# A change to a kernel

A Trainium2 kernel in Tile. Each change is traced through the code before it is run; then its result is given, and at the end why.

## The inputs

From the reference program:

~~~python
D_MODEL = 1024
BATCH = 1
SEQ = 256
DEPTH = 2
CHUNK = 64
Q_BLOCK = 128
EPS = 1e-6
NEG = -1e30
FOX_HEADS = 4
FOX_DIM = 64
DIFF_HEADS = 4
DIFF_QK = 64
DIFF_V = 2 * DIFF_QK
MLA_HEADS = 4
MLA_NOPE = 64
MLA_ROPE = 32
MLA_V = 64
MLA_Q_RANK = 256
MLA_KV_RANK = 128
ROPE_THETA = 10000.0
D_FF = 2816
CONV_W = 3
MIX_WIDTH = FOX_HEADS * FOX_DIM + DIFF_HEADS * DIFF_V + MLA_HEADS * MLA_V
IN_SIZES = (FOX_HEADS * FOX_DIM, FOX_HEADS * FOX_DIM, FOX_HEADS * FOX_DIM, FOX_HEADS,
            DIFF_HEADS * 2 * DIFF_QK, DIFF_HEADS * 2 * DIFF_QK, DIFF_HEADS * DIFF_V,
            MLA_Q_RANK, MLA_KV_RANK, MLA_ROPE)
IN_COLS = sum(IN_SIZES)
RET_HEAD_DIM = 128
RET_WIDTH = D_MODEL // 2
RET_HEADS = RET_WIDTH // RET_HEAD_DIM
HGRN_HEAD_DIM = 128
HGRN_WIDTH = D_MODEL - RET_WIDTH
HGRN_HEADS = HGRN_WIDTH // HGRN_HEAD_DIM
MIX_WIDTH_2 = RET_WIDTH + HGRN_WIDTH
IN_WIDTHS = [RET_WIDTH] * 4 + [HGRN_WIDTH] * 5
IN_COLS_2 = sum(IN_WIDTHS)
RET_CHUNK = 128
HGRN_CHUNK = 64
def setup_inputs(seed=0):
    out = dict(first_inputs(seed))
    for name, value in second_inputs(seed + 1).items():
        if name != "x":
            out[name + "_2"] = value
    return out
def setup_inputs(seed=0):
    import zlib
    import numpy as np
    out = dict(_drawn_inputs(seed))
    spreads = {}
    factors = {'q_norm_g': 8.0,
     'kv_norm_g': 6.026,
     'ret_norm_g_2': 3.542,
     'hgrn_norm_g_2': 3.692,
     'lower_bounds_2': 5.873,
     'norm2_g_2': 2.732,
     'final_norm_g_2': 2.824}
    for name, (base, spread) in spreads.items():
        noise = np.random.default_rng([zlib.crc32(name.encode()), seed]).standard_normal(out[name].shape)
        drawn = base * np.exp(spread * noise) if base else spread * noise
        out[name] = __import__('jax').numpy.asarray(drawn.astype(out[name].dtype))
    for name, factor in factors.items():
        out[name] = (out[name] * factor).astype(out[name].dtype)
    return out
~~~

## The kernel

This version passes the check below. Parts that the changes do not touch are left out, as marked.

~~~python
import math
from contextlib import ExitStack
import numpy as np
import concourse.bass as bass
import concourse.tile as tile
from concourse import mybir
from concourse._compat import with_exitstack
F32 = mybir.dt.float32
F32R = mybir.dt.float32r
U8 = mybir.dt.uint8
AF = mybir.ActivationFunctionType
OP = mybir.AluOpType
AX = mybir.AxisListType
PSUM = bass.MemoryType.PSUM
T = 256
D = 1024
KD = D // 128
DFF = 2816
NEG = -1e30
EPS = 1e-6
BIG = 3.0e38
FENCE = (1, 4)
R_LN1, R_LN2, R_DIFF, R_QN, R_KVN = 0, 16, 32, 34, 38
R_N1, R_N2, R_RET, R_HGRN, R_LB = 40, 56, 72, 80, 88
N_ROWS = 96
def host_constants():
    f = np.float32
    c = {}
    p = np.arange(128)
    t = np.arange(T)
    c["ident"] = np.eye(128, dtype=f)
    c["tri"] = np.stack([(p[:, None] + 128 * m <= t[None, :]) for m in range(2)], 1).astype(f)
    qi = np.concatenate([np.broadcast_to(p[:, None], (128, 128)),
                         np.broadcast_to(128 + p[:, None], (128, 256))], 1)
    ki = np.concatenate([np.broadcast_to(np.arange(128)[None], (128, 128)),
                         np.broadcast_to(t[None], (128, 256))], 1)
    c["fmask"] = np.where(ki <= qi, 0.0, NEG).astype(f)
    cm = (ki // 64) <= (qi // 64)
    c["cmask"] = np.where(cm, 0.0, NEG).astype(f)
    slopes = (2.0 ** (-8.0 * np.arange(1, 5, dtype=f) / 4)).astype(f)
    dist = np.abs(qi - ki).astype(f)
    c["alibi"] = np.stack([np.where(cm, -slopes[h] * dist, f(NEG)) for h in range(4)], 1).astype(f)
    inv = (1.0 / (10000.0 ** (np.arange(16, dtype=f) / 16))).astype(f)
    ang = (t.astype(f)[:, None] * inv[None]).astype(f)
    cos, sin = np.cos(ang).astype(f), np.sin(ang).astype(f)
    rp = np.concatenate([cos, cos, -sin, sin], 1).reshape(2, 128, 64).transpose(1, 0, 2)
    c["rope_a"] = np.stack([rp, rp * f(96.0 ** -0.5)], 1).astype(f)
    inv = (10000.0 ** (-np.arange(64, dtype=np.float64) / 64)).astype(f)
    ang = (t.astype(f)[None, :] * inv[p % 64][:, None]).astype(f).astype(np.float64)
    sgn = np.where(p < 64, -1.0, 1.0)[:, None]
    c["rope_b"] = np.stack([np.cos(ang), np.sin(ang) * sgn], 1).astype(f)
    c["perm"] = (p[:, None] == (p[None, :] + 64) % 128).astype(f)
    lg = np.log1p(-(2.0 ** (-5.0 - np.arange(4))))
    e = np.abs(np.arange(384)[None, :] - 128 - p[:, None])
    c["decay"] = np.stack([np.exp(lg[h] * e) * 128.0 ** -0.5 for h in range(4)], 1).astype(f)
    c["level"] = np.stack([(p[:, None] // (2 * h) == p[None, :] // (2 * h)) & (p[:, None] // h != p[None, :] // h)
                           for h in (1, 2, 4, 8, 16, 32, 64)], 1).astype(f)
    c["iota32"] = np.broadcast_to(np.arange(32, dtype=f), (128, 32))
    return {k: np.ascontiguousarray(v) for k, v in c.items()}
def halves(n=2):
    return [(slice(i * 128, i * 128 + 128)) for i in range(n)]
def interleave(dense, chain):
    active, step, ready = [], 0, None
    chain = list(chain)
    if dense:
        ready = dense[0][0](0)
    while step < len(dense) or active or chain:
        active = [g() for n, g in chain if n == step] + active
        chain = [(n, g) for n, g in chain if n > step]
        active = [g for g in active if next(g, StopIteration) is not StopIteration]
        if step < len(dense):
            now = ready
            if step + 1 < len(dense):
                ready = dense[step + 1][0](step + 1)
            dense[step][1](now)
        step += 1
class Net:
    def __init__(self, ctx, tc, a):
        self.ctx, self.tc, self.nc, self.a = ctx, tc, tc.nc, a
        self.C = self.pool(ctx, "consts")
        self.S = self.pool(ctx, "small", 8)
        self.pa = self.pool(ctx, "pacc", 4, space=PSUM)
        self.pm = self.pool(ctx, "pmm", 4, space=PSUM)
        self.n = 0
    def pool(self, ctx, name, bufs=1, **kw):
        return ctx.enter_context(self.tc.tile_pool(name=name, bufs=bufs, reuse_waits="tile", **kw))
    def nm(self, s):
        self.n += 1
        return f"{s}_{self.n}"
    def til(self, P, shape, tag, bufs=1, dt=F32):
        return P.tile(shape, dt, tag=tag, name=self.nm(tag), bufs=bufs)
    def acc(self):
        return self.pa.tile([128, 512], F32, tag="acc", name=self.nm("acc"))
    def mm(self):
        return self.pm.tile([128, 512], F32, tag="mm", name=self.nm("mm"))
    def small(self, n, tag="sm"):
        return self.S.tile([128, n], F32, tag=f"{tag}{n}", name=self.nm("sm"))
    def col(self, r):
        return self.pc[:, r:r + 1]
    def ring(self, ctx, name, size, **kw):
        self.RAW, self.ring_size, self.ring_next = self.pool(ctx, name, **kw), size, 0
    def raw(self, src, kc, n):
        t = self.RAW.tile([128, kc, n], F32, tag=f"raw{self.ring_next % self.ring_size}", name=self.nm("raw"))
        self.ring_next += 1
        self.nc.sync.dma_start(t, src)
        return t
    def split_w(self, src, kc, n, step=0, P=None):
        raw = self.raw(src, kc, n)
        with ExitStack() as st:
            if FENCE[0] <= step < FENCE[1]:
                for ins in self.fence:
                    st.enter_context(self.tc.issue_after(ins))
            return self.split_parts(raw, kc, n, P)
    def split_parts(self, raw, kc, n, P):
# ... lines 115 to 117 left out
        def part(j):
            if P is not None:
                return self.til(P, [128, u, n], "w", 8, F32R)
            self.w_next += 1
            return self.W.tile([128, u, n], F32R, tag=f"w{self.w_next % self.w_size}", name=self.nm("w" + j))
        for i in range(2):
            h, l = part("h"), part("l")
            r = raw[:, i * u:i * u + u]
            nc.scalar.copy(h, r)
            nc.vector.tensor_sub(l, r, h.bitcast(F32))
            parts.append((h, l))
        return lambda k: (parts[k // u][0][:, k % u], parts[k // u][1][:, k % u])
    def split_x(self, h, l, src, scale=None):
        nc = self.nc
        if scale is None:
            nc.scalar.copy(h, src)
            nc.vector.tensor_sub(l, src, h.bitcast(F32))
        else:
            nc.scalar.activation(h, src, AF.Copy, scale=scale)
            nc.vector.scalar_tensor_tensor(l, src, scale, h.bitcast(F32), OP.mult, OP.subtract)
    def mm_T(self, out, w, ft, x, kc=8):
        nc = self.nc
        for k in range(kc):
            wh, wl = w(k)
            xh, xl = x(k)
            a, b = wh[:, ft * 128:ft * 128 + 128], wl[:, ft * 128:ft * 128 + 128]
            nc.tensor.matmul(out, lhsT=a, rhs=xh, start=k == 0, stop=False)
            nc.tensor.matmul(out, lhsT=a, rhs=xl, start=False, stop=False)
            nc.tensor.matmul(out, lhsT=b, rhs=xh, start=False, stop=k == kc - 1)
    def mm_tok(self, out, x, m, w, c0, n, start, stop):
        nc = self.nc
        (wh, wl), (xh, xl) = w, x
        a, b = xh[:, m * 128:m * 128 + 128], xl[:, m * 128:m * 128 + 128]
        nc.tensor.matmul(out, lhsT=a, rhs=wh[:, c0:c0 + n], start=start, stop=False)
        nc.tensor.matmul(out, lhsT=a, rhs=wl[:, c0:c0 + n], start=False, stop=False)
        nc.tensor.matmul(out, lhsT=b, rhs=wh[:, c0:c0 + n], start=False, stop=stop)
    def item_T(self, w_in, c0, X, done):
        def run(w):
            ps = self.acc()
            for ft in range(2):
                self.mm_T(ps[:, ft * T:ft * T + T], w, ft, X)
            done(ps)
        return [(lambda step: self.split_w(w_in[:, c0:c0 + 256].rearrange("(k p) c -> p k c", p=128), 8, 256, step),
                 run)]
    def items_tok(self, w_in, c0, n, X, done, whole=False):
        acc = []
        def weights(kk, step):
            return self.split_w(w_in[kk * 512:kk * 512 + 512, c0:c0 + n].rearrange("(k p) c -> p k c", p=128), 4, n,
                                step)
        def item(kk):
            def run(w):
                if kk == 0:
                    acc.extend(self.acc() for m in range(2))
                for k in range(4):
                    for m in range(2):
                        self.mm_tok(acc[m][:, :n], X(kk * 4 + k), m, w(k), 0, n, kk + k == 0, kk * 4 + k == 7)
                if kk == 1:
                    done(acc)
            return (lambda step: weights(kk, step), run)
        def run_whole(ws):
            acc.extend(self.acc() for m in range(2))
            for m in range(2):
                for k in range(8):
                    self.mm_tok(acc[m][:, :n], X(k), m, ws[k // 4](k % 4), 0, n, k == 0, k == 7)
            done(acc)
        return [(lambda step: [weights(kk, step) for kk in range(2)], run_whole)] if whole else [item(0), item(1)]
    def rpow(self, ms, k):
        r = self.small(k)
        self.nc.gpsimd.tensor_tensor(r, ms, self.mhalf[:, :k], OP.pow)
        return r
    def token_ms(self, src, junk):
        nc = self.nc
        ss = self.small(2, "ss")
        for n in range(2):
            nc.scalar.activation(junk(n), src[:, n * 512:n * 512 + 512], AF.Square, scale=D ** -0.5,
                                 accum_out=ss[:, n:n + 1])
        ms = self.small(1)
        nc.vector.tensor_scalar(ms, ss[:, 0:1], ss[:, 1:2], None, OP.add)
        return ms
    def token_rstd(self, src, junk):
        ms = self.token_ms(src, junk)
        self.nc.vector.tensor_scalar(ms, ms, EPS, None, OP.add)
        return self.rpow(ms, 1)
    def gain(self, g):
        t = self.G.tile([128, D], F32, tag="g", name=self.nm("gain"), bufs=2)
        self.nc.gpsimd.dma_start(t, bass.AP(tensor=g.tensor, offset=g.offset, ap=[[0, 128], [1, D]]))
        return t
    def norm_T(self, P, g, before=None):
        nc = self.nc
        N = [slice(n * 512, n * 512 + 512) for n in range(2)]
        gb = self.gain(before) if before is not None else None
        g = self.gain(g)
        xs = self.til(P, [128, 2, D], "xs")
        xh = self.til(P, [128, KD, T], "xh", dt=F32R)
        xl = self.til(P, [128, KD, T], "xl", dt=F32R)
        for m in range(2):
            x = self.x[:, m]
            if gb is None:
                r = self.token_rstd(x, lambda n: xs[:, m, N[n]])
                for c in N:
                    nc.vector.scalar_tensor_tensor(xs[:, m, c], x[:, c], r, g[:, c], OP.mult, OP.mult)
            else:
                r1 = self.token_rstd(x, lambda n: self.mm())
                for c in N:
                    nc.vector.tensor_mul(xs[:, m, c], x[:, c], gb[:, c])
                ms = self.token_ms(xs[:, m], lambda n: self.mm())
                nc.vector.tensor_scalar(ms, ms, r1, r1, OP.mult, OP.mult)
                nc.vector.tensor_scalar(ms, ms, EPS, None, OP.add)
                r = self.rpow(ms, 1)
                nc.vector.tensor_mul(r, r, r1)
                for c in N:
                    nc.scalar.activation(x[:, c], xs[:, m, c], AF.Copy, scale=r1)
                    nc.vector.scalar_tensor_tensor(xs[:, m, c], xs[:, m, c], r, g[:, c], OP.mult, OP.mult)
            for kk in range(2):
                ps = self.mm()
                for j in range(4):
                    k = kk * 4 + j
                    nc.tensor.transpose(ps[:, j * 128:j * 128 + 128], xs[:, m, k * 128:k * 128 + 128], self.ident)
                h, l = (z[:, kk * 4:kk * 4 + 4, m * 128:m * 128 + 128] for z in (xh, xl))
                pv = ps.rearrange("p (j t) -> p j t", j=4)
                self.fence = [nc.scalar.copy(h, pv).ins, nc.vector.tensor_sub(l, pv, h.bitcast(F32)).ins]
        return lambda k: (xh[:, k], xl[:, k])
    def setup(self):
        nc, a, C = self.nc, self.a, self.C
        self.x = C.tile([128, 2, D], F32, name="x_res")
        for m in range(2):
            nc.sync.dma_start(self.x[:, m], a["x"][0, m * 128:m * 128 + 128, :])
        self.ident = C.tile([128, 128], F32, name="ident")
        nc.sync.dma_start(self.ident, a["ident"])
        self.mhalf = C.tile([128, 8], F32, name="mhalf")
        nc.vector.memset(self.mhalf, -0.5)
        self.pc = C.tile([128, N_ROWS], F32, name="pcols")
        with ExitStack() as st:
            R = self.pool(st, "rows")
            rows = R.tile([N_ROWS, 128], F32, name="rows")
            for j, (nme, r) in enumerate((("ln1_g", R_LN1), ("ln2_g", R_LN2), ("diff_norm_g", R_DIFF),
                                          ("q_norm_g", R_QN), ("kv_norm_g", R_KVN), ("norm1_g_2", R_N1),
                                          ("norm2_g_2", R_N2), ("ret_norm_g_2", R_RET), ("hgrn_norm_g_2", R_HGRN),
                                          ("lower_bounds_2", R_LB))):
                s = a[nme].rearrange("l (k p) -> (l k) p", p=128)
                (nc.scalar if j % 2 else nc.sync).dma_start(rows[r:r + s.shape[0]], s)
            ps = self.mm()
            nc.tensor.transpose(ps[:, :N_ROWS], rows, self.ident[:N_ROWS, :N_ROWS])
            nc.vector.tensor_copy(self.pc, ps[:, :N_ROWS])
    def const(self, P, name, shape, dt=F32):
        t = P.tile(shape, dt, name=f"c_{name}")
        self.nc.sync.dma_start(t, self.a[name])
        return t
    def setup_a(self, P):
# ... lines 267 to 273 left out
        lam = P.tile([128, 2, 4, 64], F32, name="lam_in")
        for j, nme in enumerate(("lam_q1", "lam_k1", "lam_q2", "lam_k2")):
            s = a[nme]
            q.dma_start(lam[:, :, j, :], bass.AP(tensor=s.tensor, offset=s.offset, ap=[[0, 128], [64, 2], [1, 64]]))
        fb = a["fgate_b"]
        self.fb = P.tile([128, 2, 4], F32, name="fgate_b")
        q.dma_start(self.fb, bass.AP(tensor=fb.tensor, offset=fb.offset, ap=[[0, 128], [4, 2], [1, 4]]))
        pr = P.tile([128, 2, 2, 64], F32, name="lam_pr")
        lv = lam.rearrange("p l (a b) d -> p l a b d", b=2)
        nc.vector.tensor_tensor(pr, lv[:, :, :, 0, :], lv[:, :, :, 1, :], OP.mult)
        sm = P.tile([128, 4], F32, name="lam_s")
        nc.vector.tensor_reduce(sm, pr.rearrange("p l a d -> p (l a) d"), AX.X, OP.add)
        ex = P.tile([128, 4], F32, name="lam_e")
        nc.scalar.activation(ex, sm, AF.Exp)
        exv = ex.rearrange("p (l a) -> p l a", a=2)
        self.lam = P.tile([128, 2], F32, name="lam")
        nc.vector.tensor_sub(self.lam, exv[:, :, 0], exv[:, :, 1])
        self.dg = P.tile([128, 2], F32, name="diff_g")
        for l in range(2):
            li = 0.8 - 0.6 * math.exp(-0.3 * l)
            nc.vector.tensor_scalar(self.lam[:, l:l + 1], self.lam[:, l:l + 1], li, None, OP.add)
            nc.vector.tensor_scalar(self.dg[:, l:l + 1], self.col(R_DIFF + l), 1.0 - li, None, OP.mult)
    def setup_conv(self, P):
        nc, a = self.nc, self.a
        self.cv = P.tile([128, 2, 4, 44], F32, name="conv_cols")
        crow = self.X.tile([44, 2, 4, 128], F32, tag="xs", name="conv_rows")
# ... lines 300 to 304 left out
        ps = self.mm()
        for l in range(2):
            for j in range(4):
                c = (l * 4 + j) * 44
                nc.tensor.transpose(ps[:, c:c + 44], crow[:, l, j, :], self.ident[:44, :44])
        nc.vector.tensor_copy(self.cv.rearrange("p a b c -> p (a b c)"), ps[:, :352])
    def softmax(self, A, ps, bias, tag):
        nc = self.nc
        ns = self.til(A, [128, 384], "ns", 3)
        mx = self.small(2, "mx")
        p = self.til(A, [128, 384], "p" + tag, 4 if tag == "0" else 3)
        rs = self.small(2, "rs")
        for m, (c, n) in enumerate(((0, 128), (128, 256))):
            nc.vector.tensor_tensor_reduce(ns[:, c:c + n], ps[:, c:c + n], bias[:, c:c + n], -1.0, BIG,
                                           OP.add, OP.min, accum_out=mx[:, m:m + 1])
            nc.scalar.activation(p[:, c:c + n], ns[:, c:c + n], AF.Exp, bias=mx[:, m:m + 1], scale=-1.0,
                                 accum_out=rs[:, m:m + 1])
        return p, rs
    def transpose_p(self, A, p):
        nc = self.nc
        ps = self.mm()
        for b in range(3):
            nc.tensor.transpose(ps[:, b * 128:b * 128 + 128], p[:, b * 128:b * 128 + 128], self.ident)
        pt = self.til(A, [128, 384], "pt", 5)
        nc.scalar.copy(pt, ps[:, :384])
        return pt
    def mixer_a(self, i, A, CA):
        nc, a = self.nc, self.a
        w_in = a["w_in"][i]
        X = self.norm_T(self.X, a["ln1_g"][i])
        tile_ = lambda shape, tag, bufs=1, dt=F32: self.til(A, shape, tag, bufs, dt)
        QT = ((0, 128), (128, 256))
        o_pairs = {}
        def pair(k0):
            if k0 not in o_pairs:
                o_pairs[k0] = (self.til(self.X, [128, 2, T], "oh", 3, F32R), self.til(self.X, [128, 2, T], "ol", 3, F32R))
            return o_pairs[k0]
        wq = tile_([128, 2, 384], "wq")
# ... lines 343 to 348 left out
        kT = A.tile([96, 4, T], F32, tag="kT", name=self.nm("kT"))
        qT = A.tile([96, 4, T], F32, tag="qT", name=self.nm("qT"))
        vm, qs = tile_([128, 2, 256], "vm"), tile_([128, 2, 4, 96], "qs")
# ... lines 352 to 409 left out
        dq, dk = tile_([128, 4, T], "dq"), tile_([128, 4, T], "dk")
        def to_sb(dst, scale):
            return lambda ps: nc.scalar.activation(dst.rearrange("p a b -> p (a b)"), ps, AF.Copy, scale=scale)
        def dv_in(acc):
            fin["dv"] = A.tile([128, 2, 512], F32, tag="qT", name=self.nm("dv"))
            for m in range(2):
                nc.scalar.copy(fin["dv"][:, m], acc[m])
        nlf = tile_([128, 2, 4], "nlf")
        def fv_in(acc):
            fin["v"] = tile_([128, 2, 260], "cq")
            for m in range(2):
                nc.vector.tensor_copy(fin["v"][:, m], acc[m][:, :260])
        def fqk_in(name, tag, scale):
            def done(ps):
                dst = fin[name] = tile_([128, 4, T], tag)
                for ft in range(2):
                    for j in range(2):
                        b = slice(64 * j, 64 * j + 64)
                        nc.scalar.activation(dst[b, 2 * ft + j], ps[b, ft * T:ft * T + T], AF.Copy, scale=scale)
            return done
        def gates():
            z, e = tile_([128, 2, 4], "z"), tile_([128, 2, 4], "e")
            nc.vector.tensor_tensor(z, fin["v"][:, :, 256:260], self.fb[:, None, i, :].to_broadcast([128, 2, 4]), OP.add)
            nc.scalar.activation(e, z, AF.Abs)
            nc.scalar.activation(e, e, AF.Exp, scale=-1.0)
            nc.scalar.activation(e, e, AF.Ln, bias=1.0)
            nc.vector.tensor_scalar(z, z, 0.0, None, OP.min)
            nc.vector.tensor_sub(nlf, e, z)
            wc = fin["w"] = self.til(self.X, [128, 2, 4, 128], "xs")
            nc.gpsimd.memset(wc, 0.0)
            for s in range(2):
                for pr in range(2):
                    for j in range(2):
                        base, b = 64 * (1 - j), s * 2 + pr
                        nc.gpsimd.tensor_copy(wc[:, :, b, base + s], nlf[:, :, 2 * pr + j])
                        nc.gpsimd.memset(wc[0:1, 0, b, base + 1 - s:base + 2 - s], -1.0 if s == 0 else 1.0)
            yield
        def forget(pr):
            ps = self.mm()
            for s, dst in ((0, fin["k"]), (1, fin["q"])):
                for m in range(2):
                    nc.tensor.matmul(ps[:, s * T:s * T + T], lhsT=fin["w"][:, m, s * 2 + pr], rhs=self.tri[:, m],
                                     start=m == 0, stop=m == 1)
                for j in range(2):
                    b = slice(64 * (1 - j), 64 * (1 - j) + 64)
                    nc.vector.tensor_copy(dst[b, 2 * pr + j], ps[b, s * T:s * T + T])
            yield from attend(0, pr, lambda h: fin["q"][:, h], lambda h: fin["k"][:, h], self.fmask,
                              lambda m, h: fin["v"][:, m, h * 64:h * 64 + 64])
        def attend(k0, pr, q, k, bias, v):
            hs = (2 * pr, 2 * pr + 1)
            sm = []
            for h in hs:
                ps = self.mm()
                nc.tensor.matmul(ps[:, 0:128], lhsT=q(h)[:, 0:128], rhs=k(h)[:, 0:128], start=True, stop=True)
                nc.tensor.matmul(ps[:, 128:384], lhsT=q(h)[:, 128:256], rhs=k(h), start=True, stop=True)
                sm.append(self.softmax(A, ps, bias, "0"))
            yield
            pts = []
            for p, rs in sm:
                ri = self.small(2)
                nc.vector.reciprocal(ri, rs)
                for m, (c, n) in enumerate(QT):
                    nc.vector.tensor_scalar(p[:, c:c + n], p[:, c:c + n], ri[:, m:m + 1], None, OP.mult)
                pts.append(self.transpose_p(A, p))
            yield
            po = self.mm()
            for kb in range(2):
                for j, h in enumerate(hs):
                    nc.tensor.matmul(po[64 * j:64 * j + 64, kb * 128:T], lhsT=v(kb, h),
                                     rhs=pts[j][:, 2 * kb * 128:2 * kb * 128 + T - kb * 128],
                                     start=kb == 0, stop=kb == 1, tile_position=(0, 64 * j))
            oh, ol = pair(k0)
            self.split_x(oh[:, pr], ol[:, pr], po[:, :T])
        def attend_diff(h):
# ... lines 484 to 489 left out
                P2.append(self.softmax(A, ps, self.alibi[:, h], str(j)))
            yield
            (p1, r1), (p2, r2) = P2
            i1, i2 = self.small(2), self.small(2)
            nc.vector.reciprocal(i1, r1)
            nc.vector.reciprocal(i2, r2)
            nc.vector.tensor_scalar(i2, i2, self.lam[:, i:i + 1], None, OP.mult)
            for m, (c, n) in enumerate(QT):
                nc.vector.tensor_scalar(p2[:, c:c + n], p2[:, c:c + n], i2[:, m:m + 1], None, OP.mult)
                nc.vector.scalar_tensor_tensor(p1[:, c:c + n], p1[:, c:c + n], i1[:, m:m + 1], p2[:, c:c + n],
                                               OP.mult, OP.subtract)
            pt = self.transpose_p(A, p1)
            yield
            while "dv" not in fin:
                yield
            po = self.mm()
            v = lambda m: fin["dv"][:, m, h * 128:h * 128 + 128]
            nc.tensor.matmul(po[:, 0:128], lhsT=pt[:, 0:128], rhs=v(0), start=True, stop=True)
            nc.tensor.matmul(po[:, 128:256], lhsT=pt[:, 128:256], rhs=v(0), start=True, stop=False)
            nc.tensor.matmul(po[:, 128:256], lhsT=pt[:, 256:384], rhs=v(1), start=False, stop=True)
            ss = self.small(2, "ss")
            od = tile_([128, 2, 128], "od", 2)
            for m in range(2):
                nc.scalar.activation(od[:, m], po[:, m * 128:m * 128 + 128], AF.Square, scale=128.0 ** -0.5,
                                     accum_out=ss[:, m:m + 1])
            nc.vector.tensor_copy(od.rearrange("p a b -> p (a b)"), po[:, :T])
            ms = self.small(2)
            nc.vector.tensor_scalar(ms, ss, EPS, None, OP.add)
            r = self.rpow(ms, 2)
            yield
            for m in range(2):
                nc.vector.tensor_scalar(od[:, m], od[:, m], r[:, m:m + 1], None, OP.mult)
            ps = self.mm()
            for m in range(2):
                nc.tensor.transpose(ps[:, m * 128:m * 128 + 128], od[:, m], self.ident)
            oh, ol = pair(2 + h // 2 * 2)
            self.split_x(oh[:, h % 2], ol[:, h % 2], ps[:, :T], self.dg[:, i:i + 1])
        mla = lambda pr: attend(6, pr, lambda h: qT[:, h], lambda h: kT[:, h], self.cmask,
                                lambda m, h: vm[:, m, h * 64:h * 64 + 64])
        dense = self.items_tok(w_in, 2308, 416, X, latent_in, True) + self.items_tok(w_in, 512, 260, X, fv_in)
        dense += self.item_T(w_in, 0, X, fqk_in("q", "fq", 0.125)) + self.item_T(w_in, 256, X, fqk_in("k", "wq", 1.0))
        for half in range(2):
            hs = slice(2 * half, 2 * half + 2)
            dense += self.item_T(w_in, 772 + 256 * half, X, to_sb(dq[:, hs], 0.125))
            dense += self.item_T(w_in, 1284 + 256 * half, X, to_sb(dk[:, hs], 1.0))
        dense += self.items_tok(w_in, 1796, 512, X, dv_in)
        dense += self.items_out(a["w_o"][i], pair, (6, 0, 2, 4))
        interleave(dense, [(1, latent), (3, gates)] + [(4 + pr, lambda pr=pr: mla(pr)) for pr in range(2)] +
                   [(5 + pr, lambda pr=pr: forget(pr)) for pr in range(2)] +
                   [(7 + h, lambda h=h: attend_diff(h)) for h in range(4)] +
                   ([(7, lambda: self.setup_conv(CA))] if i == 0 else []))
    def items_out(self, w, pair, order):
        acc = []
        def weights(k0):
            return self.split_w(w[k0 * 128:k0 * 128 + 256, :].rearrange("(k p) c -> p k c", p=128), 2, D)
        def item(j):
            last = j == len(order) - 2
            ks = order[j:] if last else order[j:j + 1]
            def run(ws):
                if j == 0:
                    acc.extend([self.acc() for n in range(2)] for m in range(2))
                self.tok_block(acc, [(pair(k0), w_) for k0, w_ in zip(ks, ws)], j == 0, last)
            return (lambda step: [weights(k0) for k0 in ks], run)
        return [item(j) for j in range(len(order) - 1)]
    def tok_block(self, acc, blocks, first, last):
# ... lines 555 to 568 left out
    def rope_a_apply(self, A, dst, src, which, m, nh):
        nc = self.nc
        tab = self.rope_a[:, which, m]
        bc = lambda c0, n: tab[:, None, c0:c0 + n].to_broadcast([128, nh, n])
        t = self.til(A, [128, nh, 32], f"rope{nh}", 2)
        nc.vector.tensor_tensor(t[:, :, 0:16], src[:, :, 16:32], bc(32, 16), OP.mult)
        nc.vector.tensor_tensor(t[:, :, 16:32], src[:, :, 0:16], bc(48, 16), OP.mult)
        nc.vector.tensor_tensor(dst, src, bc(0, 32), OP.mult)
        nc.vector.tensor_add(dst, dst, t)
    def ff_a(self, i, A):
        nc, a = self.nc, self.a
        w_up, w_down = a["w_up"][i], a["w_down"][i]
        X = self.norm_T(self.X, a["ln2_g"][i])
        acc = [[self.acc() for n in range(2)] for m in range(2)]
        NB, LAG = DFF // 256, 3
        def up(b):
            ps, y = [], []
            for s in range(2):
# ... lines 587 to 592 left out
                for j in range(2):
                    ft = s * 22 + b * 2 + j
                    cw = lambda r: self.cv[:, i, r, ft:ft + 1]
                    pj, yj = ps[s][:, j * T:j * T + T], y[s][:, j]
                    nc.scalar.activation(yj, pj, AF.Identity, bias=cw(3), scale=cw(2))
                    for d in (1, 2):
                        nc.vector.scalar_tensor_tensor(yj[:, d:], pj[:, :T - d], cw(2 - d), yj[:, d:],
                                                       OP.mult, OP.add)
            hh = self.til(A, [128, 2, T], "hh", LAG + 1, F32R)
            hl = self.til(A, [128, 2, T], "hl", LAG + 1, F32R)
# ... lines 603 to 606 left out
        def weights(b, P=None):
            return self.split_w(w_down[b * 256:b * 256 + 256, :].rearrange("(k p) c -> p k c", p=128), 2, D, P=P)
        H = {}
# ... lines 610 to 616 left out
    def final_norm(self, P, g):
        nc = self.nc
        t = self.til(P, [128, 2, D], "xs")
        nc.gpsimd.dma_start(t[:, 0], bass.AP(tensor=g.tensor, offset=g.offset, ap=[[0, 128], [1, D]]))
        for m in range(2):
            r = self.token_rstd(self.x[:, m], lambda n: t[:, 1, n * 512:n * 512 + 512])
            for n in range(2):
                c = slice(n * 512, n * 512 + 512)
                nc.vector.scalar_tensor_tensor(self.x[:, m, c], self.x[:, m, c], r, t[:, 0, c], OP.mult, OP.mult)
    def setup_b(self, P):
# ... lines 627 to 631 left out
        self.wr = P.tile([128, 2, KD, 16], F32, name="w_router")
        for l in range(2):
            nc.sync.dma_start(self.wr[:, l], self.a["w_router_2"][l].rearrange("(k p) e -> p k e", p=128))
        self.level = P.tile([128, 7, 128], U8, name="level")
        with ExitStack() as s:
            Q = self.pool(s, "level_rows")
# ... lines 638 to 641 left out
        e = P.tile([128, 2, 4], F32, name="lb_e")
# ... lines 643 to 650 left out
        self.lb = P.tile([128, 4], F32, name="lb")
        nc.vector.tensor_add(self.lb, e[:, 0], e[:, 1])
        nc.vector.tensor_sub(self.lb, self.lb, e[:, 0])
        self.omlb = P.tile([128, 4], F32, name="omlb")
        nc.vector.tensor_scalar(self.omlb, self.lb, -1.0, 1.0, OP.mult, OP.add)
    def mixer_b(self, i, A):
        nc, a = self.nc, self.a
        w_in = a["w_in_2"][i]
        X = self.norm_T(self.X, a["norm1_g_2"][i], a["final_g"] if i == 0 else None)
        tile_ = lambda shape, tag, bufs=1, dt=F32: self.til(A, shape, tag, bufs, dt)
        cs = 128.0 ** -0.5
        TS = halves()
        o_pairs = {}
        def pair(k0):
            if k0 not in o_pairs:
                o_pairs[k0] = (self.til(self.X, [128, 2, T], "oh", 3, F32R), self.til(self.X, [128, 2, T], "ol", 3, F32R))
            return o_pairs[k0]
        ZQ, ZK = tile_([128, 2, 4, T], "ZQ"), tile_([128, 2, 4, T], "ZK")
        F = [[tile_([128, 4, T], f"F0{d}") for d in range(2)]]
        q2, ks = tile_([128, 4, T], "q2"), tile_([128, 4, T], "ks")
        AT = tile_([128, 2, 4, T], "AT")
# ... lines 672 to 674 left out
            def done(ps):
                pv = ps.rearrange("p (h t) -> p h t", h=2)
                nc.scalar.activation(F[0][d][:, hs], pv, AF.Sigmoid)
                nc.scalar.activation(ZK[:, 1 - d, hs], pv, AF.Sigmoid, scale=-1.0)
                if i > 0:
                    for h in (2 * half, 2 * half + 1):
                        nc.vector.tensor_scalar(F[0][d][:, h], F[0][d][:, h], self.omlb[:, h:h + 1],
                                                self.lb[:, h:h + 1], OP.mult, OP.add)
                        nc.vector.tensor_scalar(ZK[:, 1 - d, h], ZK[:, 1 - d, h], self.omlb[:, h:h + 1], None,
                                                OP.mult)
            return done
        def q_in(half):
            hs = slice(2 * half, 2 * half + 2)
            def done(ps):
                sg = tile_([128, 512], "sg", 2)
                nc.scalar.activation(sg, ps, AF.Sigmoid)
                nc.gpsimd.tensor_tensor(ks[:, hs], ZK[:, 0, hs], ZK[:, 1, hs], OP.add)
                nc.vector.scalar_tensor_tensor(q2[:, hs].rearrange("p a b -> p (a b)"), ps, cs, sg, OP.mult, OP.mult)
                for d in range(2):
                    nc.vector.tensor_tensor(ZQ[:, d, hs], F[0][d][:, hs], q2[:, hs], OP.mult)
            return done
        def zview(z, off, n, step):
            zz = z.rearrange("p d h t -> p (d h t)")[:, off:off + 1]
            return bass.AP(tensor=zz.tensor, offset=zz.offset,
                           ap=[list(zz.ap[0]), [step + 4 * T, 2], [2 * step, n // (2 * step)], [1, step]])
        def recurrence():
# ... lines 701 to 706 left out
            for j in range(7):
                h_ = 1 << j
                iv = lambda v: v.rearrange("p (n two r) -> p two n r", two=2, r=h_)
                KC = tile_([128, 4, T], "KC", 2)
# ... lines 711 to 728 left out
                if j < 6:
                    f = tile_([128, 2, 4, T >> j + 1], f"F{2 - (j + 1) % 2}")
                    F.append([f[:, d] for d in range(2)])
                    if j == 0:
                        for d in range(2):
                            nc.vector.tensor_tensor(f[:, d].rearrange("p h n -> p (h n)"), Fv[d][:, :, 0],
                                                    Fv[d][:, :, 1], OP.mult)
                    else:
                        fv = fw.rearrange("p d h (n two) -> p d (h n) two", two=2)
                        nc.vector.tensor_tensor(f.rearrange("p d h n -> p d (h n)"), fv[:, :, :, 0], fv[:, :, :, 1],
# ... lines 739 to 741 left out
            for m in range(2):
                ps = self.mm()
                for h in range(4):
                    nc.tensor.matmul(ps[:, h * 128:h * 128 + 128], lhsT=ZK[:, m, h, TS[m]],
                                     rhs=ZQ[:, 1 - m, h, TS[1 - m]], start=True, stop=True)
                nc.scalar.copy(AT[:, m, :, TS[1 - m]], ps.rearrange("p (h t) -> p h t", h=4))
        def recurrence_out():
            o.append(self.til(self.X, [128, 2, 512], "xs"))
            for m in range(2):
                ph = self.mm()
# ... lines 752 to 755 left out
                ss = self.small(1, "ss")
                nc.scalar.activation(o[0][:, m], ph, AF.Square, scale=512.0 ** -0.5, accum_out=ss)
                ms = self.small(1)
                nc.vector.tensor_scalar(ms, ss, EPS, None, OP.add)
                r = self.rpow(ms, 1)
                nc.scalar.activation(o[0][:, m], ph, AF.Copy, scale=r)
            yield
        def recurrence_gate():
            for m in range(2):
                nc.vector.tensor_mul(o[0][:, m], o[0][:, m], val["hg"][:, m])
            yield
            for pr in range(2):
                ps = self.mm()
                oh, ol = pair(4 + 2 * pr)
                for j in range(2):
                    for m in range(2):
                        nc.tensor.transpose(ps[:, j * T + m * 128:j * T + m * 128 + 128],
                                            o[0][:, m, (2 * pr + j) * 128:(2 * pr + j) * 128 + 128], self.ident)
                    self.split_x(oh[:, j], ol[:, j], ps[:, j * T:j * T + T], self.col(R_HGRN + 4 * i + 2 * pr + j))
        val = {}
        def rope_in(name, half):
            def done(ps):
                if half == 0:
                    val[name] = self.til(self.X, [128, 4, T], "xs") if name == "rq" else tile_([128, 4, T], "F01")
                dst = val[name][:, 2 * half:2 * half + 2]
                raw = tile_([128, 512], "sg", 2)
                nc.scalar.copy(raw, ps)
                sw = self.mm()
                nc.tensor.matmul(sw, lhsT=self.perm, rhs=raw, start=True, stop=True)
# ... lines 785 to 790 left out
        def copy_in(name, tag):
            def done(acc):
                dst = val[name] = tile_([128, 2, 512], tag)
                for m in range(2):
                    nc.scalar.copy(dst[:, m], acc[m])
            return done
        def silu_in(name, tag):
            def done(acc):
                dst = val[name] = tile_([128, 2, 512], tag)
                for m in range(2):
                    nc.scalar.activation(dst[:, m], acc[m], AF.Sigmoid)
                    nc.vector.tensor_mul(dst[:, m], dst[:, m], acc[m])
            return done
        def retention(h):
            ps = self.mm()
            for s in range(2):
                nc.tensor.matmul(ps[:, s * T:s * T + T], lhsT=val["rk"][:, h, TS[s]], rhs=val["rq"][:, h], start=True, stop=True)
            ra = tile_([128, 2, T], "tmp", 2)
            for s in range(2):
                nc.vector.tensor_tensor(ra[:, s], ps[:, s * T:s * T + T],
                                        self.decay[:, h, 128 - 128 * s:384 - 128 * s], OP.mult)
            yield
            po = self.mm()
            for m in range(2):
                for s in range(2):
                    nc.tensor.matmul(po[:, m * 128:m * 128 + 128], lhsT=ra[:, s, TS[m]],
                                     rhs=val["rv"][:, s, h * 128:h * 128 + 128], start=s == 0, stop=s == 1)
            ss = self.small(2, "ss")
            od = tile_([128, 2, 128], "od", 2)
            for m in range(2):
                nc.scalar.activation(od[:, m], po[:, m * 128:m * 128 + 128], AF.Square, scale=128.0 ** -0.5,
                                     accum_out=ss[:, m:m + 1])
            ms = self.small(2)
            nc.vector.tensor_scalar(ms, ss, EPS, None, OP.add)
            r = self.rpow(ms, 2)
            for m in range(2):
                nc.vector.scalar_tensor_tensor(od[:, m], po[:, m * 128:m * 128 + 128], r[:, m:m + 1],
                                               val["rg"][:, m, h * 128:h * 128 + 128], OP.mult, OP.mult)
            yield
            ps = self.mm()
            for m in range(2):
                nc.tensor.transpose(ps[:, TS[m]], od[:, m], self.ident)
            oh, ol = pair(h // 2 * 2)
            self.split_x(oh[:, h % 2], ol[:, h % 2], ps[:, :T], self.col(R_RET + 4 * i + h))
        dense = self.items_tok(w_in, 1024, 512, X, copy_in("rv", "rv"), True)
        for d, c0 in ((1, 2560), (0, 3072)):
            for half in range(2):
                dense += self.item_T(w_in, c0 + 256 * half, X, f_in(d, half))
        for half in range(2):
            dense += self.item_T(w_in, 2048 + 256 * half, X, q_in(half))
        for c0, name in ((0, "rq"), (512, "rk")):
            for half in range(2):
                dense += self.item_T(w_in, c0 + 256 * half, X, rope_in(name, half))
        dense += self.items_tok(w_in, 1536, 512, X, silu_in("rg", "F00"))
        dense += self.items_tok(w_in, 3584, 512, X, copy_in("hv", "ks"))
        dense += self.items_tok(w_in, 4096, 512, X, silu_in("hg", "q2"))
        dense += self.items_out(a["w_out_2"][i], pair, (0, 2, 4, 6))
        interleave(dense, [(7, recurrence)] + [(12 + h, lambda h=h: retention(h)) for h in range(4)] +
                   [(16, recurrence_out), (17, recurrence_gate)])
    def experts(self, i, A):
        nc, a = self.nc, self.a
        tile_ = lambda shape, tag, bufs=1, dt=F32: self.til(A, shape, tag, bufs, dt)
        gc = lambda k: self.col(R_N2 + i * 8 + k)
        TS = halves()
        wr = self.wr[:, i]
        xs = self.til(self.X, [128, 2, D], "xs")
        for m in range(2):
            r = self.token_rstd(self.x[:, m], lambda n: xs[:, m, n * 512:n * 512 + 512])
            for n in range(2):
                c = slice(n * 512, n * 512 + 512)
                nc.vector.tensor_scalar(xs[:, m, c], self.x[:, m, c], r, None, OP.mult)
        xT = self.til(self.X, [128, KD, T], "xe")
        for kk in range(KD // 2):
            ps = self.mm()
            for m in range(2):
                for j in range(2):
                    k = kk * 2 + j
                    nc.tensor.transpose(ps[:, j * T + m * 128:j * T + m * 128 + 128], xs[:, m, k * 128:k * 128 + 128],
                                        self.ident)
            nc.scalar.activation(xT[:, 2 * kk], ps[:, :T], AF.Copy, scale=gc(2 * kk))
            nc.vector.tensor_scalar(xT[:, 2 * kk + 1], ps[:, T:], gc(2 * kk + 1), None, OP.mult)
        lp = self.mm()
        for k in range(KD):
            nc.tensor.matmul(lp[0:16, :T], lhsT=wr[:, k], rhs=xT[:, k], start=k == 0, stop=k == KD - 1)
        lT = A.tile([16, T], F32, tag="wk", name=self.nm("lT"))
        nc.vector.tensor_copy(lT, lp[0:16, :T])
        lp = self.mm()
        for m in range(2):
            nc.tensor.transpose(lp[:, m * 16:m * 16 + 16], lT[:, TS[m]], self.ident[:16, :16])
        lv = lp[:, :32].rearrange("p (m e) -> p m e", m=2)
        nmx = self.small(2, "mx")
        nc.vector.tensor_reduce(nmx, lv, AX.X, OP.max, negate=True)
# ... lines 883 to 889 left out
        ps = self.mm()
        for m in range(2):
            nc.tensor.transpose(ps[0:16, TS[m]], af[:, m], self.ident)
        e16 = lambda tag, n=T: A.tile([16, n], F32, tag=tag, name=self.nm(tag))
        wk, top, sel, cum = e16("wk"), e16("top", 8), e16("sel"), e16("cum")
# ... lines 895 to 898 left out
        nc.vector.tensor_scalar(sel, wk, 0.0, None, OP.is_lt)
        nc.vector.tensor_tensor_scan(cum, sel, sel, 0.0, OP.add, OP.max)
        nc.vector.tensor_mul(cum, cum, sel)
        ps = self.mm()
        for m in range(2):
            nc.tensor.transpose(ps[:, m * 16:m * 16 + 16], cum[:, TS[m]], self.ident[:16, :16])
        pos = tile_([128, 2, 16], "pos")
        nc.vector.tensor_scalar(pos.rearrange("p m e -> p (m e)"), ps[:, :32], -1.0, None, OP.add)
        oh = self.til(self.X, [128, 2, 16, 32], "onehot", dt=F32R)
        for m in range(2):
            nc.vector.tensor_tensor(oh[:, m], self.iota32[:, None, :].to_broadcast([128, 16, 32]),
                                    pos[:, m, :, None].to_broadcast([128, 16, 32]), OP.is_equal)
        xsh = self.til(self.X, [128, 2, D], "xh", dt=F32R)
        xsl = self.til(self.X, [128, 2, D], "xl", dt=F32R)
        for m in range(2):
# ... lines 914 to 938 left out
        def product(w, rows, lhs, acc, first, last):
            tl = [self.raw(w[e0:e0 + 2, rows, :].rearrange("e p f -> p e f"), 2, 1024) for e0 in (4 * g, 4 * g + 2)]
            for n in range(2):
                for e in range(4):
                    nc.tensor.matmul(acc[n][32 * e:32 * e + 32], lhsT=lhs(e),
                                     rhs=tl[e // 2][:, e % 2, n * 512:n * 512 + 512], start=first, stop=last,
                                     tile_position=(0, 32 * e))
        for g in range(4):
            G = [self.acc() for n in range(2)]
            U = [self.acc() for n in range(2)]
# ... lines 949 to 964 left out
            Y = [self.mm() for n in range(2)]
# ... lines 966 to 976 left out
    def weight_pools(self, ctx, name):
        self.G = self.pool(ctx, f"gains_{name}", side="right")
        self.ring(ctx, f"raw_{name}", 3, side="right")
        self.W, self.w_size, self.w_next = self.pool(ctx, f"split_{name}", side="right"), 12, 0
    def run(self, out):
        nc = self.nc
        self.setup()
        with ExitStack() as sw:
            self.weight_pools(sw, "a")
            with ExitStack() as s:
                CA = self.pool(s, "consts_a")
                for i in range(2):
                    with ExitStack() as s2:
                        A = self.pool(s2, f"mix_a{i}")
                        self.X = self.pool(s2, f"mix_ax{i}")
                        self.mixer_a(i, A, CA)
                    with ExitStack() as s2:
                        A = self.pool(s2, f"ff_a{i}")
# ... lines 995 to 997 left out
            CB = self.pool(s, "consts_b")
# ... lines 999 to 1009 left out
    def run_mixer_b(self, i):
        with ExitStack() as s:
            A = self.pool(s, f"mix_b{i}")
            self.X = self.pool(s, f"mix_bx{i}")
            self.mixer_b(i, A)
    def run_experts(self, i):
        with ExitStack() as s:
            self.ring(s, f"raw_e{i}", 15)
            A = self.pool(s, f"exp_{i}")
            self.X = self.pool(s, f"exp_x{i}", side="right")
            self.experts(i, A)
@with_exitstack
def tile_kernel(ctx: ExitStack, tc: tile.TileContext, a, out):
    Net(ctx, tc, a).run(out)
_INS = ['x', 'ln1_g', 'w_in', 'fgate_b', 'lam_q1', 'lam_k1', 'lam_q2', 'lam_k2', 'diff_norm_g', 'q_norm_g', 'w_uq',
# ... lines 1025 to 1027 left out
_OUT = ((1, 256, 1024), 'float32')
def kernel(**inputs):
# ... lines 1030 to 1035 left out
    for name, v in given.items():
        key = f"in_{name}_dram"
        arrays[key] = v
        args[name] = nc.dram_tensor(key, v.shape, mybir.dt.from_np(v.dtype), kind="ExternalInput").ap()
    out = nc.dram_tensor("out_0_dram", _OUT[0], mybir.dt.from_np(np.dtype(_OUT[1])), kind="ExternalOutput").ap()
# ... lines 1041 to 1045 left out
~~~

## The check

Each version is built for the chip and then run in the instruction-level simulator with its race detector on. The run must end, and the outputs must be finite and agree with the reference within bounds. A version can fail by a data race, a semaphore race, a deadlock, NaN or inf, wrong values, a read of memory that it has not written, or a refusal by the build. The simulator fills memory that was never written with NaN and refuses most reads of bytes that still belong to an earlier tile. Tile gives a tile its slot at its first write; tiles of one tag take their slots in the order in which the code first writes them, while other ready work may be reordered; a deadlock over slots is found when the kernel is built.

## Change 1, to the kernel above

~~~diff
--- before.py
+++ after.py
@@ -20,6 +20,7 @@
 EPS = 1e-6
 BIG = 3.0e38
 FENCE = (1, 4)
+PRI = 100
 R_LN1, R_LN2, R_DIFF, R_QN, R_KVN = 0, 16, 32, 34, 38
 R_N1, R_N2, R_RET, R_HGRN, R_LB = 40, 56, 72, 80, 88
 N_ROWS = 96
@@ -65,7 +66,7 @@
     if dense:
         ready = dense[0][0](0)
     while step < len(dense) or active or chain:
-        active = [g() for n, g in chain if n == step] + active
+        active = active + [g() for n, g in chain if n == step]
         chain = [(n, g) for n, g in chain if n > step]
         active = [g for g in active if next(g, StopIteration) is not StopIteration]
         if step < len(dense):
@@ -211,31 +212,32 @@
         xh = self.til(P, [128, KD, T], "xh", dt=F32R)
         xl = self.til(P, [128, KD, T], "xl", dt=F32R)
         for m in range(2):
-            x = self.x[:, m]
-            if gb is None:
-                r = self.token_rstd(x, lambda n: xs[:, m, N[n]])
-                for c in N:
-                    nc.vector.scalar_tensor_tensor(xs[:, m, c], x[:, c], r, g[:, c], OP.mult, OP.mult)
-            else:
-                r1 = self.token_rstd(x, lambda n: self.mm())
-                for c in N:
-                    nc.vector.tensor_mul(xs[:, m, c], x[:, c], gb[:, c])
-                ms = self.token_ms(xs[:, m], lambda n: self.mm())
-                nc.vector.tensor_scalar(ms, ms, r1, r1, OP.mult, OP.mult)
-                nc.vector.tensor_scalar(ms, ms, EPS, None, OP.add)
-                r = self.rpow(ms, 1)
-                nc.vector.tensor_mul(r, r, r1)
-                for c in N:
-                    nc.scalar.activation(x[:, c], xs[:, m, c], AF.Copy, scale=r1)
-                    nc.vector.scalar_tensor_tensor(xs[:, m, c], xs[:, m, c], r, g[:, c], OP.mult, OP.mult)
-            for kk in range(2):
-                ps = self.mm()
-                for j in range(4):
-                    k = kk * 4 + j
-                    nc.tensor.transpose(ps[:, j * 128:j * 128 + 128], xs[:, m, k * 128:k * 128 + 128], self.ident)
-                h, l = (z[:, kk * 4:kk * 4 + 4, m * 128:m * 128 + 128] for z in (xh, xl))
-                pv = ps.rearrange("p (j t) -> p j t", j=4)
-                self.fence = [nc.scalar.copy(h, pv).ins, nc.vector.tensor_sub(l, pv, h.bitcast(F32)).ins]
+            with self.tc.high_priority(offset=PRI):
+                x = self.x[:, m]
+                if gb is None:
+                    r = self.token_rstd(x, lambda n: xs[:, m, N[n]])
+                    for c in N:
+                        nc.vector.scalar_tensor_tensor(xs[:, m, c], x[:, c], r, g[:, c], OP.mult, OP.mult)
+                else:
+                    r1 = self.token_rstd(x, lambda n: self.mm())
+                    for c in N:
+                        nc.vector.tensor_mul(xs[:, m, c], x[:, c], gb[:, c])
+                    ms = self.token_ms(xs[:, m], lambda n: self.mm())
+                    nc.vector.tensor_scalar(ms, ms, r1, r1, OP.mult, OP.mult)
+                    nc.vector.tensor_scalar(ms, ms, EPS, None, OP.add)
+                    r = self.rpow(ms, 1)
+                    nc.vector.tensor_mul(r, r, r1)
+                    for c in N:
+                        nc.scalar.activation(x[:, c], xs[:, m, c], AF.Copy, scale=r1)
+                        nc.vector.scalar_tensor_tensor(xs[:, m, c], xs[:, m, c], r, g[:, c], OP.mult, OP.mult)
+                for kk in range(2):
+                    ps = self.mm()
+                    for j in range(4):
+                        k = kk * 4 + j
+                        nc.tensor.transpose(ps[:, j * 128:j * 128 + 128], xs[:, m, k * 128:k * 128 + 128], self.ident)
+                    h, l = (z[:, kk * 4:kk * 4 + 4, m * 128:m * 128 + 128] for z in (xh, xl))
+                    pv = ps.rearrange("p (j t) -> p j t", j=4)
+                    self.fence = [nc.scalar.copy(h, pv).ins, nc.vector.tensor_sub(l, pv, h.bitcast(F32)).ins]
         return lambda k: (xh[:, k], xl[:, k])
     def setup(self):
         nc, a, C = self.nc, self.a, self.C
@@ -508,7 +510,7 @@
             nc.tensor.matmul(po[:, 128:256], lhsT=pt[:, 128:256], rhs=v(0), start=True, stop=False)
             nc.tensor.matmul(po[:, 128:256], lhsT=pt[:, 256:384], rhs=v(1), start=False, stop=True)
             ss = self.small(2, "ss")
-            od = tile_([128, 2, 128], "od", 2)
+            od = tile_([128, 2, 128], "od", 4)
             for m in range(2):
                 nc.scalar.activation(od[:, m], po[:, m * 128:m * 128 + 128], AF.Square, scale=128.0 ** -0.5,
                                      accum_out=ss[:, m:m + 1])
@@ -527,7 +529,7 @@
         mla = lambda pr: attend(6, pr, lambda h: qT[:, h], lambda h: kT[:, h], self.cmask,
                                 lambda m, h: vm[:, m, h * 64:h * 64 + 64])
         dense = self.items_tok(w_in, 2308, 416, X, latent_in, True) + self.items_tok(w_in, 512, 260, X, fv_in)
-        dense += self.item_T(w_in, 0, X, fqk_in("q", "fq", 0.125)) + self.item_T(w_in, 256, X, fqk_in("k", "wq", 1.0))
+        dense += self.item_T(w_in, 0, X, fqk_in("q", "qs", 0.125)) + self.item_T(w_in, 256, X, fqk_in("k", "wq", 1.0))
         for half in range(2):
             hs = slice(2 * half, 2 * half + 2)
             dense += self.item_T(w_in, 772 + 256 * half, X, to_sb(dq[:, hs], 0.125))
@@ -816,7 +818,7 @@
                     nc.tensor.matmul(po[:, m * 128:m * 128 + 128], lhsT=ra[:, s, TS[m]],
                                      rhs=val["rv"][:, s, h * 128:h * 128 + 128], start=s == 0, stop=s == 1)
             ss = self.small(2, "ss")
-            od = tile_([128, 2, 128], "od", 2)
+            od = tile_([128, 2, 128], "od", 4)
             for m in range(2):
                 nc.scalar.activation(od[:, m], po[:, m * 128:m * 128 + 128], AF.Square, scale=128.0 ** -0.5,
                                      accum_out=ss[:, m:m + 1])
~~~

### Trace

1. Hunks, in order.
 - `PRI = 100`: a new constant.
 - `interleave`: new generators go to the end of `active` instead of the front. This alters the first-write order of tags `mm`, `od`, `oh`/`ol` and small tags such as `sm2`.
 - `norm_T`: the body of the `m` loop is wrapped in `tc.high_priority(offset=PRI)`. Tiles `xs`, `xh`, `xl` and `mm` are involved.
 - `attend_diff`: `od` goes from 2 to 4 slots of 1024 B.
 - `fqk_in("q", ...)`: tag `fq` becomes `qs`.
 - `retention`: `od` goes from 2 to 4 slots.

2. `interleave`, steps of `mixer_a`. `dense` has 1 whole item (step 0), fv (1, 2), q (3), k (4), dq/dk (5 to 8), dv (9, 10) and output (11, 12, 13). In each step the generators advance before `dense[step][1]`, as before. Only the order within a step changes. Does any generator rely on a later-started one having gone first? At step 4 `mla(0)` reads `qT` and `kT`. The old order put it ahead of `latent`, so in the passing code `latent` had to write them by step 3. The new order runs `latent` no later relative to it. This closes.

3. `gates` at step 3 reads `fin["v"]`, set by the dense run of step 2. It yields only at its end, so `fin["w"]` exists for `forget(0)` at step 5. `fin["q"]` and `fin["k"]` come from the dense runs of steps 3 and 4. Each is set before step 5.

4. Slots of `p0` (4). Step 4: mla0 takes 2. Step 5, new order: mla0 transposes its pair and frees it, then mla1 and forget0 take 2 each, so 4 are live. Step 6: mla0 finishes, mla1 and forget0 free theirs, forget1 takes 2. Step 7: forget1 frees its pair and d0 takes one. The old order asked for six at step 5 before the release was written, so the new order asks for less.

5. Slots of `pt` (5). Step 5: 2 live. Step 6: mla0 consumes 2, then mla1 and forget0 write 4. Step 7: those 4 are consumed and forget1 writes 2. Step 8: forget1 consumes, d0 writes 1. Steps 9 and 10 add d1 and d2. Step 11: d0, d1 and d2 consume, d3 writes. The largest count is 4.

6. `attend_diff` waits at `while "dv" not in fin`. `dv` is set at dense step 10, so at step 11 d0, d1 and d2 pass and d3 does its second phase. Each passing one makes `ms` and `r` in tag `sm2`: 6 tiles, plus `i1` and `i2` of d3, gives 8 of 8 slots. At step 12 d0, d1 and d2 read `r` before d3 writes its own. `od` has 3 live at step 11; at step 12 they are read before the fourth is written, within 4 slots. Each `po` is consumed in its phase, so `mm` banks are not held across a yield.

7. Pairs, 3 slots of `oh`/`ol`. Pair 6 comes at step 6, pair 0 at step 7, pair 2 at step 12 from d0, pair 4 at step 12 from d2. The fourth needs pair 6 released. Its reader is output item 0, `order` (6, ...), at step 11, which needs four `acc` banks. The dv banks are freed at step 10 by `nc.scalar.copy(fin["dv"][:, m], acc[m])`. Does item 2 at step 13 read complete pairs? d3 runs phase 2 at 11, phase 3 at 12 and its end at 13, ahead of the dense run. All halves are written.

8. `setup_conv` at step 7 takes tag `xs` after `wc`. The last readers of `wc` are in forget1's first phase at step 6. In time.

9. `mixer_b`. Dense: 0; f 1 to 4; q 5, 6; rope 7 to 10; rg 11, 12; hv 13, 14; hg 15, 16; output 17, 18, 19. ret0 starts at 12 and reads `val["rg"]` at 13, set at dense 12. At step 16 ret2 ends, ret3 is in phase 2, then `recurrence_out` takes `xs` from `rq`, whose last reader is ret3's first phase at 15. At 17 ret3 ends, `recurrence_out` ends, then the gate reads `hg` from dense 16. Pair 0 appears at 14 and pair 2 at 16, then pairs 4 and 6 at 18; pair 6 needs pair 0 freed, which item 0 reads at 17. No circle.

10. `recurrence` may overlap retention at steps 12 to 14; its body is partly left out. It is now written first in each step. Its tiles do not depend on retention's, and `ra` of an earlier step is read by matmuls needing only an `mm` bank and `rv`. The printed lines give no circle.

11. `high_priority`: can it take a bank ahead of turn? Tiles of one tag keep the code's order of first writes, and real dependencies remain. The `junk` tiles from `self.mm()` are writes only. `self.fence` still holds the last two instructions, which depend on no weight split, so `issue_after` for steps 1 to 3 adds no back edge.

12. `od` slots in `retention`: ret h writes in phase 2 and reads in phase 3 one step later, so two are live. Within tag `od`, extra slots only remove waits for a slot; their space is counted in step 14.

13. Tag `qs`. The old tile [128, 2, 4, 96] is 3072 B; the new [128, 4, 256] is 4096 B, so the slot grows. Does anything use the old `qs` after the new tile is first written at dense step 3? `latent` is left out, but per step 2 it finishes `qT` by step 3's advance, which precedes `dense[3]`, and the scaled query `qs` feeds `qT`. So release comes first. Who fills the new tile? `fqk_in` writes partitions 64j..64j+63 of head 2ft+j, and `forget` writes the other 64 from `ps`. Together they cover 128 partitions and 256 columns before `attend` reads. Neither old bytes nor NaN remain. The release does not wait on the new `q`, so no circle.

14. Space. In mix_a: fq -4096, qs +1024, od +2048, net -1024 B. In mix_b: +2048 B. A sum there: base constants 9120, small about 2048, consts_b about 10848, gains 8192, raw 24576, split 49152, X 36864. A holds ZQ, ZK, AT, KC 32768, then F00, F01, F1, q2, ks, sg, tmp, rv, od 36864, and F2 2048. The total is about 212480 B of the about 208 KiB that the Trainium skill's SBUF page leaves after the descriptor scratch. Several of these tiles are in left-out lines (`tmp`'s widest form, consts_b), so the total cannot be formed exactly. It fits on the printed lines, narrowly.

15. Weighing. Every order change shortens or keeps lifetimes. The riskiest new access is the forget query in slot `qs`; it is closed by `mla` reading `qT` at step 4, after `latent`'s transposes. The remaining doubt is space in mix_b. The forecast is that the version will pass.

Verdict before the run: it passes the check (chance of passing: 82 in 100).

### Result

The version passed the check.

## Why change 1 passed

A near version deadlocked:

~~~text
DeadlockException: Deadlock detected!
Tile gain_862_4840 (needed by I-4841, InstDMACopy from kernel.py::204) is waiting for a slot of tag 'g' of pool 'gains_a' (bufs=2); all of that tag's slots are held by gain_308_1518, gain_557_3479.
Tile od_269_1308 (needed by I-1309, InstActivation from kernel.py::515) is waiting for a slot of tag 'od' of pool 'mix_a0' (bufs=2); all of that tag's slots are held by od_259_1282, od_264_1295.
Tile raw_358_1851 (needed by I-1852, InstDMACopy from kernel.py::106) is waiting for a slot of tag 'raw2' of pool 'raw_a' (bufs=1); all of that tag's slots are held by raw_333_1641.
[cut]
~~~

From that version to this one:

~~~diff
--- before.py
+++ after.py
@@ -511,5 +511,5 @@
             nc.tensor.matmul(po[:, 128:256], lhsT=pt[:, 256:384], rhs=v(1), start=False, stop=True)
             ss = self.small(2, "ss")
-            od = tile_([128, 2, 128], "od", 2)
+            od = tile_([128, 2, 128], "od", 4)
             for m in range(2):
                 nc.scalar.activation(od[:, m], po[:, m * 128:m * 128 + 128], AF.Square, scale=128.0 ** -0.5,
@@ -530,5 +530,5 @@
                                 lambda m, h: vm[:, m, h * 64:h * 64 + 64])
         dense = self.items_tok(w_in, 2308, 416, X, latent_in, True) + self.items_tok(w_in, 512, 260, X, fv_in)
-        dense += self.item_T(w_in, 0, X, fqk_in("q", "fq", 0.125)) + self.item_T(w_in, 256, X, fqk_in("k", "wq", 1.0))
+        dense += self.item_T(w_in, 0, X, fqk_in("q", "qs", 0.125)) + self.item_T(w_in, 256, X, fqk_in("k", "wq", 1.0))
         for half in range(2):
             hs = slice(2 * half, 2 * half + 2)
@@ -819,5 +819,5 @@
                                      rhs=val["rv"][:, s, h * 128:h * 128 + 128], start=s == 0, stop=s == 1)
             ss = self.small(2, "ss")
-            od = tile_([128, 2, 128], "od", 2)
+            od = tile_([128, 2, 128], "od", 4)
             for m in range(2):
                 nc.scalar.activation(od[:, m], po[:, m * 128:m * 128 + 128], AF.Square, scale=128.0 ** -0.5,
~~~

The place most likely to break is step 11 of `mixer_a`. `fin["dv"]` is set by dense step 10, so heads 0, 1 and 2 leave `while "dv" not in fin` together. Each writes an `od` whose last reader is its transpose at step 12. That makes three live tiles, and `od = tile_([128, 2, 128], "od", 4)` holds them.

With two slots the near version stopped: `od_269_1308` waited while `od_259_1282` and `od_264_1295` held both.

The likely circle follows from the stated rule that tiles of one tag are first written in code order:
- Head 2's Square waits for `od`, so its `ms` and `r` (tag `sm2`) are not written.
- Head 3's `i1` and `i2` come after them in the same tag, so its `transpose_p` bank is not written.
- Head 0's final `ps = self.mm()` comes after that bank, so `od_259` is never released.

The message prints no `sm2` or `mm` entry, and part of it is cut. The `g` and `raw2` waits are likely downstream.

The kernel before the change also had two slots and three such tiles. `[g() ...] + active` protected it. Head 3's `i1`, `i2` and transpose bank were written before the three `od` tiles, and head 3's `po` at step 12 needed no `od`. Head 2's final bank could therefore follow and free a slot.

On a chip. No chip run of this version is shown, and a pass in the simulator leaves that open.

The trace in hindsight. The forecast was right. Step 6 decided it: "`od` has 3 live at step 11", within 4 slots. It did not show that two slots would close a circle through `sm2` and `mm`.

Step 12 is false in "so two are live". With older generators first, head h's final transposes are written before head h+1's `od`, so one is live.

Step 15 is false in "Every order change shortens or keeps lifetimes". The near version, which has the new order and two `od` slots, deadlocked. Its "riskiest new access", the query in `qs`, is not in that version, which still uses tag `fq`; the risk that stopped that version was the order of first writes.

Steps 2, 10 and 13 rested on left-out `latent` or `recurrence`, and step 14 on left-out constants. The pass settles the open doubts about `qs` and about space in `mix_b` for this build.

To carry over. When a change reorders generators that share tags, count the tiles live at the step where several waiting generators resume together. Then follow first-write order through every shared tag (here `od`, `sm2` and `mm`) to see whether the reader that frees a slot can still be reached.
